# A change to a kernel

A Trainium2 kernel in raw Bass. Each change is traced through the code before it is run; then its result is given, and at the end why.

## The inputs

From the reference program:

~~~python
D_MODEL = 1024
BATCH = 1
SEQ = 512
DEPTH = 1
GRID_W = 64
PLE_DIM = 256
ATT_HEADS = 8
ATT_KV_HEADS = 2
HEAD_DIM = 128
Q_BLOCK = 128
ROPE_THETA = 10000.0
DN_HEADS = 8
DN_DK = 128
DN_DV = 128
CONV_K = 5
CHUNK = 64
EPS = 1e-6
ATT_W = ATT_HEADS * HEAD_DIM
KV_W = ATT_KV_HEADS * HEAD_DIM
DN_KW = DN_HEADS * DN_DK
DN_VW = DN_HEADS * DN_DV
IN_SIZES = (ATT_W, KV_W, KV_W, ATT_W,
            DN_KW, DN_KW, DN_VW, 2 * DN_HEADS, 2 * DN_HEADS, DN_VW,
            D_MODEL, D_MODEL)
IN_W = ATT_W + 2 * KV_W + ATT_W + 2 * DN_KW + DN_VW + 4 * DN_HEADS + DN_VW + 2 * D_MODEL
CTX_LEN = 256
GLA_HEADS = 4
GLA_DK = 64
GLA_DV = 128
GLA_WIDTH = GLA_HEADS * GLA_DV
GATE_RANK = 16
GATE_NORMALIZER = 16.0
POOL_WINDOWS = (2, 4, 8, 16)
POOL_GROUP = 128
POOL_WIDTH = POOL_GROUP * len(POOL_WINDOWS)
MIX_WIDTH = GLA_WIDTH + POOL_WIDTH
Q_COLS = GLA_HEADS * GLA_DK
K_COLS = GLA_HEADS * GLA_DK
V_COLS = GLA_WIDTH
G_COLS = GLA_WIDTH
A_COLS = 2 * GATE_RANK
OFF_K = Q_COLS
def setup_inputs(seed=0):
    out = dict(first_inputs(seed))
    for name, value in second_inputs(seed + 1).items():
        if name != "x":
            out[name + "_2"] = value
    return out
def setup_inputs(seed=0):
    import zlib
    import numpy as np
    out = dict(_drawn_inputs(seed))
    spreads = {}
    factors = {'q_norm': 7.639,
     'k_norm': 8.0,
     'ple_norm': 3.0,
     'norm1_g_2': 3.633,
     'b_decay_2': 3.991,
     'gla_norm_g_2': 23.201,
     'pool_scale_2': 15.747,
     'dn_norm': 5.037,
     'norm_post': 3.817,
     'norm2_g_2': 8.0}
    for name, (base, spread) in spreads.items():
        noise = np.random.default_rng([zlib.crc32(name.encode()), seed]).standard_normal(out[name].shape)
        drawn = base * np.exp(spread * noise) if base else spread * noise
        out[name] = __import__('jax').numpy.asarray(drawn.astype(out[name].dtype))
    for name, factor in factors.items():
        out[name] = (out[name] * factor).astype(out[name].dtype)
    return out
~~~

## The kernel

This version passes the check below. Parts that the changes do not touch are left out, as marked.

~~~python
from contextlib import ExitStack
import numpy as np
import concourse.bass as bass
from concourse import mybir
F32 = mybir.dt.float32
U32 = mybir.dt.uint32
ALU = mybir.AluOpType
ACT = mybir.ActivationFunctionType
AXX = mybir.AxisListType.X
P = 128
SEQ, DM = 512, 1024
NT = SEQ // P
KC = DM // P
EPS = 1e-6
HD = 128
NH, NKV = 8, 2
# ... lines 17 to 27 left out
NE, NG, EPG, DE = 32, 4, 8, 256
CAP = 64
# ... lines 30 to 35 stand in the diff
WC = 256
CK = 64
# ... lines 38 to 42 left out
C_BLE = C_DG + CK
C_BGE, C_BGT, C_BLT = C_BLE + P, C_BLE + 2 * P, C_BLE + 3 * P
C_EPS = C_BLE + 4 * P
C_IOTA = C_EPS + 4
C_TOK = C_IOTA + CAP
# ... lines 48 to 50 left out
C_N = C_SEL + 32
V_PRE, V_DN, V_N1, V_N2, V_GLA, V_PS, V_BADA, V_C, V_CC = 0, 8, 9, 17, 25, 26, 30, 78, 86
V_N = 94
def shape_constants():
# ... lines 55 to 71 left out
    c[:, C_BLT:C_BLT + P] = same & (p < f)
    c[:, C_EPS] = EPS
# ... lines 74 to 81 stand in the diff
    nf = HD // 4
    inv = (np.float32(ROPE_THETA) ** (-np.arange(nf, dtype=np.float32) / np.float32(nf))).astype(np.float32)
    t = np.arange(SEQ)
    ang = np.concatenate([(t // GRID_W).astype(np.float32)[:, None] * inv,
# ... lines 86 to 101 left out
class Lane:
    def __init__(self, eng, chain):
        self.eng, self.chain = eng, chain
        self.raised, self.followed = {}, {}
        self.i, self.per, self.at = None, {}, None
    def value(self, table, sem):
        n = table[sem]
        if self.i is None or not self.per.get((id(table), sem), 0):
            return n
        return self.i * self.per[(id(table), sem)] + n
    def did(self, ins, sem=None, also=()):
        sem = self.chain if sem is None else sem
        ins.then_inc(sem, 1)
        self.raised[sem] = self.raised.get(sem, 0) + 1
        self.eng.wait_ge(sem, self.value(self.raised, sem))
        for s in also:
            self.raise_(s)
    def go(self, ins, sem=None):
        sem = self.chain if sem is None else sem
        ins.then_inc(sem, 1)
        self.raised[sem] = self.raised.get(sem, 0) + 1
    def raise_(self, sem, n=1):
        self.raised[sem] = self.raised.get(sem, 0) + n
        self.eng.sem_inc(sem, n)
    def need(self, sem, n=1):
        self.followed[sem] = self.followed.get(sem, 0) + n
        self.eng.wait_ge(sem, self.value(self.followed, sem))
    def enter(self, i, raised, followed):
        self.i = i
        self.per = {}
        for s, n in raised.items():
            self.raised.setdefault(s, 0)
            self.per[(id(self.raised), s)] = n
        for s, n in followed.items():
            self.followed.setdefault(s, 0)
            self.per[(id(self.followed), s)] = n
        self.at = (dict(self.raised), dict(self.followed))
    def done(self):
        self.i, self.per = None, {}
    def leave(self, turns):
        for table, before in ((self.raised, self.at[0]), (self.followed, self.at[1])):
# ... lines 143 to 147 left out
def build(nc, a, out, dumps):
    ctx = ExitStack()
    with ctx:
        def sb(name, *shape):
            return ctx.enter_context(nc.sbuf_tensor(name, [P, *shape], F32))
        def sem(name):
            return ctx.enter_context(nc.semaphore(name))
        const = sb("const", C_N)
# ... lines 156 to 166 left out
        spare = const[:, C_EPS + 3:C_EPS + 4]
# ... lines 168 to 174 left out
        ss = small[:, 0:64]
# ... lines 176 to 189 left out
        arena = sb("arena", ARENA)
        top = [0]
        def at(off, *shape):
            n = int(np.prod(shape))
            assert off + n <= ARENA, (off, n)
            top[0] = off + n
            v = arena[:, off:off + n]
            if len(shape) == 1:
                return v
            names = "abcde"[:len(shape)]
            return v.rearrange(f"p ({' '.join(names)}) -> p {' '.join(names)}",
                               **{k: s for k, s in zip(names[1:], shape[1:])})
        K = 256
        hT = at(0, KC, SEQ)
        mixT = at(16 * K, KC, SEQ)
        B = 32 * K
# ... lines 206 to 217 left out
        top[0] = B + 76 * K
# ... lines 219 to 250 left out
        top[0] = D + 16 * K
# ... lines 252 to 315 left out
        top[0] = G + 2048
# ... lines 317 to 333 left out
        x3 = x1
        x3n = at(B, NT, DM)
        h3T = h2T
        rowf = at(B + 16 * K, DM)
# ... lines 338 to 349 left out
        rround = at(top[0], 2 * NT, ROUNDS)
        rfirst = at(top[0], NT, 2)
        rplaced = at(top[0], 2 * NT, CAP)
        rtok = at(top[0], NT, 2, NE)
# ... lines 354 to 357 left out
        sil = at(8 * K, 2, DE)
        hid = at(10 * K, 2, DE)
# ... lines 360 to 363 left out
        pick = at(top[0], NT, 2, NE)
        picked = at(top[0], NT, NE)
        ewt = at(top[0], NT, 2)
        slot_f = at(top[0], NT, 2)
# ... lines 368 to 374 stand in the diff
        ygat = at(top[0], 2, NT, DM)
# ... lines 376 to 394 stand in the diff
        names = """chain_v chain_s chain_p phase full_v free_v full_s free_s w_used ld_const ld_vecs ld_x ld_rope
            ld_gpar ld_res ld_p ld_ctx ld_small ld_rowf ld_wrt cols_ready silu_z xn_ready hT_ready
            rs_in rs_out atok_ready rope_ready qkT_ready negmax_ready probs_ready probsn_ready pT_ready
            oT_ready oz_ready ga_ready ga_step gg_ready gG_ready conv_ready silu_ready
            half_ready row_ready sq_ready on_ready dz_ready mixT_ready mo_ready
# ... lines 400 to 406 stand in the diff
        for n in """mix_kept kk_ready bx_ready be_ready bn_ready bsub_ready rhs_ready ex_ready e_ready cc_ready z_ready
                tte_ready tt_ready vb_ready r_ready vn_ready kdec_ready st_ready o_ready at_pre at_ready sum_ready qs_ready tap_ready rk_in rk_out bt_ready
                part_ready term_ready mid_ready held_ready add_ready raw_ready corner_ready gate_ready term_q_ready""".split():
# ... lines 410 to 418 stand in the diff
        weights, slot_group = [], []
        def stream(key, src, col, n):
            weights.append((key, src[:, col:col + n].rearrange("(c p) n -> p c n", p=P), src.shape[0] // P, n))
# ... lines 422 to 463 left out
        slot_of, before, turn_of, last = [], [], [], {}
        for end, many in slot_group:
            start = len(slot_of)
            for n in range(start, end):
# ... lines 468 to 471 left out
                last[k] = (n, turn_of[-1])
        wslot = [wslot01[:, 0, :], wslot01[:, 1, :], arena[:, ARENA - 2 * KC * WC:ARENA - KC * WC],
                 arena[:, ARENA - KC * WC:ARENA]]
        at_key = {key: n for n, (key, _, _, _) in enumerate(weights)}
# ... lines 476 to 485 stand in the diff
        def last_of(eng):
            eng.wait_ge(s["turns_ready"], 1)
            return eng.value_load(turns_u[0:1, 1:2], min_val=HALF - 1, max_val=ROUNDS * HALF - 1)
# ... lines 489 to 566 left out
        def scale_rows(eng, L, V, g):
            for x in range(2):
                o = inv_N[HX[x], g, :, :]
                b = inv_b[HX[x], g, :]
                rows_ = b.unsqueeze(2).broadcast_to([CK, 32, 32]) if x == g else b.unsqueeze(1).broadcast_to([CK, 32, 32])
# ... lines 572 to 585 left out
        def _(sp):
            issued = [0]
            def load(dst, src, name):
                sp.dma_start(dst, src).then_inc(s[name], 16)
            def stream_to(key):
                while True:
                    n = issued[0]
                    k, src, _, _ = weights[n]
                    if before[n] >= 0:
                        sp.wait_ge(s["w_used"], before[n] + 1)
                    sp.dma_start(slot_view(n), src).then_inc(s["ld_w", slot_of[n]], 16)
# ... lines 597 to 606 stand in the diff
                load(xt[:, t, :], a["x"][0, t * P:(t + 1) * P, :], "ld_x")
            load(const[:, :], a["c_masks"], "ld_const")
# ... lines 609 to 625 left out
            sp.wait_ge(s["phase"], 4 * 3)
# ... lines 627 to 638 left out
            sp.wait_ge(s["phase"], 4 * 4)
            load(bdec, a["b_decay_2"].rearrange("a d k -> a (d k)").partition_broadcast(P), "ld_small")
            sp.dma_start(gs_dram[0, :].rearrange("(c p) -> p c", p=P), gain[:, 16:24],
                         allow_slow_non_contiguous=True).then_inc(s["ld_gs"], 16)
            sp.dma_start(gs_dram[1, :].rearrange("(c p) -> p c", p=P), mod[:, 24:32, 0],
                         allow_slow_non_contiguous=True).then_inc(s["ld_gs"], 16)
            load(wpool, a["w_pool_2"][0].rearrange("g c d -> c g d"), "ld_small")
            for g in range(2):
                sp.dma_start(pm[:, g, :, :], a["c_pool"][:, g, :, :]).then_inc(s["ld_pm", g], 16)
            sp.wait_ge(s["wdec_zero"], 1)
# ... lines 649 to 653 left out
            for g in range(2, 4):
                sp.wait_ge(s["pool_used"], g - 1)
                sp.dma_start(pm[:, g % 2, :, :], a["c_pool"][:, g, :, :]).then_inc(s["ld_pm", g % 2], 16)
            stream_to(("wo2", 1))
            sp.wait_ge(s["ld_gs"], 32)
            load(gsp[:, :, :], gs_dram.rearrange("a (p c) -> p a c", p=P), "ld_gs")
            load(wrt[:, :, 0:4], a["w_router_group_2"][0].rearrange("(c p) n -> p c n", p=P), "ld_wrt")
            load(wrt[:, :, 4:36], a["w_router_expert_2"][0].rearrange("(c p) n -> p c n", p=P), "ld_wrt")
            wo2 = a["w_out_2"][0].rearrange("(c p) n -> p c n", p=P)
            sp.wait_ge(s["kst_ready"], NT + NTC)
            load(wo23[0], wo2[:, :, 2 * WC:3 * WC], "ld_small")
# ... lines 665 to 715 stand in the diff
            for name, ap in dumps:
                sp.dma_start(name, ap).then_inc(s["ld_out"], 16)
            sp.wait_ge(s["ld_out"], 16 * (NT + len(dumps)))
        @block.tensor
        def _(pe):
# ... lines 721 to 725 left out
            def bank(r):
                n = jobs[r]
                if n >= 4:
                    pe.wait_ge(s["free_" + r], n - 3)
                jobs[r] += 1
                return banks[r][:, n % 4, :]
            def slot(key):
# ... lines 733 to 737 left out
            def used(n=1):
# ... lines 739 to 810 left out
            def turn_chunks(v):
# ... lines 812 to 815 left out
                m.then_inc(s["full_s"], 1)
# ... lines 817 to 820 left out
            def ada_rows():
                w = slot(("ada", ada[0]))
                strips(bank("s"), csilu, w, WC).then_inc(s["full_s"], 1)
                used()
                ada[0] += 1
            def ada_turn():
# ... lines 827 to 831 left out
                m.then_inc(s["full_s"], 1)
# ... lines 833 to 848 left out
            strips(bank("s"), w, hT, SEQ).then_inc(s["full_s"], 1)
# ... lines 850 to 1132 left out
            for b in range(2):
# ... lines 1134 to 1137 left out
                if b == 0:
                    pe.wait_ge(s["ld_small"], 16 * 10)
                    L.need(s["a2_ready"], 2)
                    for t in range(NT + NTC):
                        mm(bank("v"), a2T[:, t * P:(t + 1) * P], wdec, start=True, stop=True)\
                            .then_inc(s["full_v"], 1)
            L.need(s["p2_ready"], 2 * NT)
            for g in range(4 + 1):
                if g < 4:
                    pe.wait_ge(s["ld_pm", g % 2], 16 * (g // 2 + 1))
                    o = bank("v")
                    product(o, [(p2[:, k, g * P:(g + 1) * P], pm[:, g % 2, k, :]) for k in range(NT)])\
                        .then_inc(s["full_v"], 1)
                    pe.drain().then_inc(s["pool_used"], 1)
                if g >= 1:
                    L.need(s["mT_ready"])
                    o = bank("s")
                    mm(o, wpool[:, g - 1, :], pmT[:, (g - 1) % 2, :], start=True, stop=True)\
                        .then_inc(s["full_s"], 1)
            phase(5)
            L.need(s["la_ready"], NT + NTC)
            for d in range(2):
                for m2 in range(2):
# ... lines 1161 to 1164 left out
                    m.then_inc(s["full_s"], 1)
# ... lines 1166 to 1168 left out
                    m.then_inc(s["full_s"], 1)
            for t in range(NT + NTC):
# ... lines 1171 to 1174 left out
                m.then_inc(s["full_s"], 1)
            L.need(s["kst_ready"], NT + NTC)
            L.need(s["k2_ready"])
            for n in range(12):
                for d in range(2):
# ... lines 1180 to 1187 left out
                    m.then_inc(s["full_v"], 1)
                if n % 2 == 0 and n < 2 * H2:
# ... lines 1190 to 1197 left out
                    for hh in range(2):
                        m[hh].then_inc(s["full_v"], 1)
            for c0 in (0, 4):
# ... lines 1201 to 1204 left out
                m.then_inc(s["full_v"], 1)
            L.need(s["sc_ready"], 2 * H2)
            L.need(s["sprev_ready"])
            for m2 in range(2):
# ... lines 1209 to 1220 left out
                for hh in range(2):
                    m[hh].then_inc(s["full_s"], 1)
            pe.drain().then_inc(s["gla_used"], 1)
# ... lines 1224 to 1237 left out
            m.then_inc(s["full_s"], 1)
            first = [bank("v") for _ in range(4)]
# ... lines 1240 to 1244 left out
            for h in range(H2):
                hq = slice(h * 32, (h + 1) * 32)
                mm(bank("s"), fold[hq, 0:1].broadcast_to([32, P]), rr[hq, :], start=True, stop=True)\
                    .then_inc(s["full_s"], 1)
            L.need(s["cat_ready"], 8)
            for b in range(4):
                for c in range(4):
                    m = mm(first[b][:, 0:WC], catT[:, c, 0:P], wo2[b][:, c, :], start=False, stop=(c == 3))
                m.then_inc(s["full_v"], 1)
# ... lines 1254 to 1267 left out
            mm(o[:, 0:NT * NE], ones, ahead[:, 0:NT * NE], start=False, stop=True)
            mm(o[:, NT * NE:(NT + 1) * NE], ones, ahead[:, NT * NE:], start=True, stop=True)\
                .then_inc(s["full_v"], 1)
            o = bank("v")
# ... lines 1272 to 1278 stand in the diff
            m.then_inc(s["full_v"], 1)
            for c0 in (0, 4):
                o = bank("v")
                for c in range(4):
# ... lines 1283 to 1358 stand in the diff
            seen = [0]
            A = nc.scalar.activation
            def full():
                L.need(s["full_s"])
                seen[0] += 1
                return pss[:, (seen[0] - 1) % 4, :]
            def evict(dst, n, sig, func=ACT.Copy, **kw):
                b = full()
                src = b[:, 0:n]
                if len(dst.shape) == 3:
                    src = src.rearrange("p (a b) -> p a b", b=dst.shape[2])
# ... lines 1370 to 1384 left out
            def turned(dst, t, gains, shifts):
                b = full()
                for c in range(4, KC):
                    o, src = dst[:, c, t * P:(t + 1) * P], b[:, (c - 4) * P:(c - 3) * P]
# ... lines 1389 to 1413 left out
            def corner_of(u, dst, func):
                act.wait_ge(s["full_v"], SEVEN_JOB[u] + 1)
# ... lines 1416 to 1430 left out
            for u in range(3):
                hold_first(u, held_q)
                if u == 0:
                    act.wait_ge(s["full_v"], SEVEN_JOB[u] + 1)
                    L.did(A(corner_t(atok, u, 0, 0), seven_bank(u, 0), ACT.Copy), s["corner_ready"])
                hold_third(u, held_q)
                if u:
                    act.wait_ge(s["full_v"], SEVEN_JOB[u] + 1)
# ... lines 1439 to 1677 left out
            q0 = seen[0]
            def silu_of(k, job):
                L.need(s["full_s"])
                L.need(s["sil_used"])
                L.did(A(sil[:, k, :], pss[:, (q0 + job) % 4, 0:DE], ACT.Silu), None, [s["sil_ready"]])
            def hid_turned(k, job):
# ... lines 1684 to 1706 stand in the diff
        def _(pool):
            L = Lane(pool, s["chain_p"])
# ... lines 1709 to 1718 left out
            def diagonal(n):
# ... lines 1720 to 1723 left out
                src = TT32[:, g, q * 8:(q + 1) * 8, :].unsqueeze(2).broadcast_to([P, NH, 2, 32])
# ... lines 1725 to 1764 left out
            def last_part(u, part):
                a12 = slot_view(seven_slots(u)[0])[:, 4:8, :]
                if u:
                    pool.wait_ge(s["full_v"], SEVEN_JOB[u - 1] + 2)
# ... lines 1769 to 1783 left out
            pool.wait_ge(s["full_s"], score_job[6 * NT - 1] + 1)
# ... lines 1785 to 1836 left out
            nc.gpsimd.memset(wdec, 0.0).then_inc(s["wdec_zero"], 1)
            phase(5)
# ... lines 1839 to 1853 stand in the diff
                pool.sem_inc(s["icol_ready"], -1)
            L.need(s["index_ready"])
# ... lines 1856 to 1864 stand in the diff
                gather(k)
            L.need(s["index_ready"])
            last = last_of(pool)
# ... lines 1868 to 1874 stand in the diff
                    pool.wait_ge(s["xe_ready"], i * 4 + (2 * k + 6))
                    list_rows(icol, k, index[:, bass.ds(i * 2 + (k + 4), 1)])
# ... lines 1877 to 1880 left out
            for k in range(2):
                pool.wait_ge(s[f"xg_k{k}"], last * 16 + 32)
                pool.wait_ge(s[f"st_y{k}"], last * 16 + 32)
        @block.vector
        def _(dve):
# ... lines 1886 to 1888 left out
            def full():
                L.need(s["full_v"])
                seen[0] += 1
                return psv[:, (seen[0] - 1) % 4, :]
# ... lines 1893 to 1901 left out
            def mul(o, x, y, *sig):
                L.did(V.tensor_tensor(o, x, y, ALU.mult), *sig)
            def add(o, x, y, *sig):
                L.did(V.tensor_tensor(o, x, y, ALU.add), *sig)
# ... lines 1906 to 2001 left out
            L.did(V.tensor_copy(gb[:, :, :], b[:, 0:NT * 32].rearrange("p (t n) -> p t n", t=NT)), s["free_v"])
            for i in range(NH * NT + 1):
                if i < NH * NT:
                    dve.wait_ge(s["full_s"], score_job[i] + 1)
# ... lines 2006 to 2289 left out
                L.did(V.tensor_copy(v2[:, NT + t, 0:256], b[:, 0:256]), s["free_v"])
# ... lines 2291 to 2300 left out
                    L.did(V.tensor_copy(v2[:, t, b2 * 256:(b2 + 1) * 256], b[:, 0:256]), s["free_v"])
# ... lines 2302 to 2359 left out
                L.did(V.tensor_copy(gtrow[:, c0:c0 + 512], b), s["free_v"])
# ... lines 2361 to 2366 left out
            for h in range(H2):
                dve.wait_ge(s["full_s"], S_NORM + H2)
# ... lines 2369 to 2375 left out
                L.did(V.tensor_copy(lg[:, t, :], b[:, 0:NG + NE]), s["free_v"])
# ... lines 2377 to 2419 left out
            L.did(V.tensor_tensor(lexp[:, :, NG], e2, e1, ALU.subtract), s["lg_ready"])
# ... lines 2421 to 2442 left out
            L.did(V.tensor_tensor(rplaced, along(slf, CAP), places, ALU.is_equal), s["first_ready"])
            L.did(V.tensor_reduce(tmax[:, 2:3], b[:, NT * NE:(NT + 1) * NE], AXX, ALU.max), s["free_v"])
            L.did(V.tensor_copy(ycol, spare.broadcast_to([P, 2])))
            L.did(V.tensor_tensor(rpast, along(slf, ROUNDS - 1), over(rthr, 2 * NT), ALU.is_ge))
            L.did(V.tensor_reduce(rnd, rpast, AXX, ALU.add))
            fst = rfirst.rearrange("p t k -> p (t k)")
            L.did(V.scalar_tensor_tensor(fst, rnd, float(-CAP), slf, ALU.mult, ALU.add))
# ... lines 2450 to 2463 stand in the diff
                mul(tok_at[:, t], rtok[:, t].unsqueeze(2).broadcast_to([P, 2, ROUNDS, NE]),
                    rround[:, 2 * t:2 * t + 2, :].unsqueeze(3).broadcast_to([P, 2, ROUNDS, NE]), s["table_ready"])
            L.did(V.tensor_scalar(tmax[:, 8:8 + ROUNDS], iota[:, 0:ROUNDS], float(CAP), tmax[:, 2:3], ALU.mult, ALU.is_lt))
# ... lines 2467 to 2486 stand in the diff
                    cs = slice(h * 512, (h + 1) * 512)
# ... lines 2488 to 2531 stand in the diff
    import concourse.bacc as bacc
    from concourse.bass_utils import run_bass_kernel_spmd
# ... lines 2534 to 2542 left out
~~~

## The check

Each version is built for the chip and then run in the instruction-level simulator with its race detector on. The run must end, and the outputs must be finite and agree with the reference within bounds. A version can fail by a data race, a semaphore race, a deadlock, NaN or inf, wrong values, a read of memory that it has not written, or a refusal by the build. The simulator fills memory that was never written with NaN and refuses most reads of bytes that still belong to an earlier tile. The race detector takes semaphore waits and drains, with what follows from them, as order. Queue order serves between TensorE's matmuls and transposes, except in the row-tile case below; on another engine it does not order a compute instruction's write after an earlier compute instruction's read, whatever the distance. It also counts as data races, when nothing orders them, two engines on one PSUM bank and 32-partition quadrant, reads included; two matmuls from different row tiles of one tiling mode into one bank and quadrant; and two Pool instructions in which different Q7 cores both read or both write the same 16 partitions, the cores being counted from each operand's start partition. A wait on an engine's compute instruction covers its earlier compute instructions. Most reads of SBUF or PSUM bytes last written under another tensor's name are refused, padding included.

## Change 1, to the kernel above

~~~diff
--- before.py
+++ after.py
@@ -30,6 +30,7 @@
 ROUNDS = SEQ // CAP
 NOWHERE = 4 * SEQ
 NP = 16
+RING = 3
 O_AQ, O_AK, O_AV, O_AZ = 0, 1024, 1280, 1536
 O_DQ, O_DB, O_DZ, O_GA, O_GD = 2560, 5632, 5664, 6688, 7712
 O2_Q, O2_K, O2_V, O2_G, O2_A, O2_P = 0, 256, 512, 1024, 1536, 1568
@@ -74,8 +75,8 @@
     c[:, C_EPS + 1] = HD * EPS
     c[:, C_EPS + 2] = 1.0
     c[:, C_IOTA:C_IOTA + CAP] = np.arange(CAP)
-    c[:, C_EPS + 3] = np.where(i < P - 1, NOWHERE, 2 * SEQ)
-    c[:, C_TOK:C_TOK + 2 * NT] = p + P * (np.arange(2 * NT) // 2) + SEQ * (np.arange(2 * NT) % 2) - NOWHERE
+    c[:, C_EPS + 3] = np.where(i < P - 1, NOWHERE, SEQ)
+    c[:, C_TOK:C_TOK + 2 * NT] = p + P * (np.arange(2 * NT) // 2) - NOWHERE
     c[:, C_LT:C_LT + P] = p < f
     c[:, C_REV:C_REV + EPG] = EPG - np.arange(EPG)
     c[:, C_SEL:C_SEL + 32] = p % 32 == np.arange(32)[None, :]
@@ -368,7 +369,7 @@
         tmax = at(top[0], 16)
         turns_u = at(top[0], 2).bitcast(U32)
         index = at(top[0], ROUNDS * NP + 4).bitcast(U32)
-        y_index = at(top[0], ROUNDS * NP).bitcast(U32)
+        w_slot = at(top[0], ROUNDS * NP)
         icol = at(top[0], 2).bitcast(U32)
         ycol = at(top[0], 2).bitcast(U32)
         zero = arow[:, 0, 0:P]
@@ -376,19 +377,22 @@
         Y = top[0] - 2 * NT * DM
         after_ygat = top[0]
         tok_at = at(0, NT, 2, ROUNDS, NE)
+        wgt_at = at(top[0], NT, 2, ROUNDS, NE)
         win = [win01[:, 0], win01[:, 1], wslot01[:, :, :].rearrange("p a (c n) -> p (a c) n", n=2 * DE),
-               at(Y, KC, 2 * DE)]
+               at(Y, KC, 2 * DE), at(B, KC, 2 * DE), at(B + 32 * K, KC, 2 * DE)]
+        top[0] = Y + KC * 2 * DE
         wout = [wout01[:, 0], wout01[:, 1], at(top[0], 2, DM), at(top[0], 2, DM)]
         assert top[0] <= after_ygat
         top[0] = after_ygat
-        row_f = at(top[0], ROUNDS * NP)
-        row_k = at(top[0], ROUNDS * NP)
+        wpick = at(top[0], NT, 2, NE)
         tround = at(top[0], NT, 2)
+        wout += [at(top[0], 2, DM), at(16 * K, 2, DM)]
+        dummy = const[:, 0:DM]
         def scratch(name, *shape):
             return nc.dram_tensor(name, list(shape), F32, kind="Internal").ap()
         xn_dram = scratch("xn_dram", SEQ + 1, DM)
         mix_dram = scratch("mix_dram", P * KC * SEQ)
-        y_dram = scratch("y_dram", 2 * SEQ + 1, DM)
+        x3_dram = scratch("x3_dram", SEQ + 1, DM)
         gs_dram = scratch("gs_dram", 2, DM)
         psv = ctx.enter_context(nc.psum_tensor("psv", [P, 4, 512], F32))
         pss = ctx.enter_context(nc.psum_tensor("pss", [P, 4, 512], F32))
@@ -400,7 +404,7 @@
             x1_ready x1T_ready pinT_ready sg_ready x2_ready mod_ready h2_ready hc_ready p2_ready mT_ready
             k2_ready a2_ready absz_ready lz_ready la_ready bexp_ready qb_ready kexp_ready kst_ready
             sprev_ready sc_ready o2_ready sq2_ready rt2_ready cat_ready x3_ready h3_ready lg_ready
-            lexp_ready ld_out win_used wout_used ld_gs yb_ready hidT_ready sil_ready hid_ready out_ready picked_ready icol_ready xn_saved gla_used first_ready
+            lexp_ready ld_out win_used wout_used ld_gs yb_ready hidT_ready sil_ready hid_ready out_ready picked_ready icol_ready rows_saved gla_used first_ready
             table_ready index_ready xg_k0 xg_k1 xe_ready st_y0 st_y1
             turns_ready sil_used pool_used csilu_zero wdec_zero dbp_ready""".split()
         s = {n: sem(n) for n in names}
@@ -410,9 +414,10 @@
             s[n] = sem(n)
         for k in range(4):
             s["ld_w", k] = sem(f"ld_w{k}")
-            s["ygat_ready", k] = sem(f"ygat_ready{k}")
+            s["x3_back", k] = sem(f"x3_back{k}")
         for k in range(2):
             s["ld_pm", k] = sem(f"ld_pm{k}")
+        for k in range(RING):
             s["ld_win", k] = sem(f"ld_win{k}")
             s["ld_wout", k] = sem(f"ld_wout{k}")
         w1, w2 = a["w_in"][0], a["w_in_2"][0]
@@ -476,10 +481,12 @@
         def slot_view(n):
             _, _, kc, m = weights[n]
             return wslot[slot_of[n]][:, 0:kc * m].rearrange("p (c n) -> p c n", c=kc)
-        win_src = a["w_expert_in_2"][0].rearrange("(i k) (p c) n -> i k p c n", k=4, p=P)
-        wout_src = a["w_expert_out_2"][0].rearrange("(i k) (p c) n -> i k p c n", k=4, p=P)
-        win_next, wout_next = win_src[1:NE // 4], wout_src[1:NE // 4]
+        win_src = a["w_expert_in_2"][0].rearrange("(x i) (p c) n -> i x p c n", x=2, p=P)
+        wout_src = a["w_expert_out_2"][0].rearrange("(x i) (p c) n -> i x p c n", x=2, p=P)
         HALF = NP // 2
+        def ring_turn(n):
+            return n % RING, n // RING + 1
+        per_slot = [len(range(k, NP, RING)) for k in range(RING)]
         def rounds_of(eng):
             eng.wait_ge(s["turns_ready"], 1)
             return eng.value_load(turns_u[0:1, 0:1], min_val=1, max_val=ROUNDS)
@@ -597,10 +604,16 @@
                     issued[0] += 1
                     if k == key:
                         return
-            def load_win(k, w_in):
-                sp.dma_start(win[k], w_in).then_inc(s["ld_win", k // 2], 16)
-            def load_wout(k, w_out):
-                sp.dma_start(wout[k], w_out).then_inc(s["ld_wout", k // 2], 16)
+            def load_win(n, x):
+                k = n % RING
+                sp.dma_start(win[2 * k + x], win_src[n % NP, x]).then_inc(s["ld_win", k], 16)
+            def load_wout(n, x):
+                k = n % RING
+                sp.dma_start(wout[2 * k + x], wout_src[n % NP, x]).then_inc(s["ld_wout", k], 16)
+            def save(t):
+                sp.wait_ge(s["x3_ready"], t + 1)
+                load(xn_dram[t * P:(t + 1) * P, :], x3n[:, t, :], "rows_saved")
+                load(x3_dram[t * P:(t + 1) * P, :], x3[:, t, :], "rows_saved")
             def rows(dst, row, src, n):
                 sp.dma_start(dst[row:row + n, :], src.rearrange("(r n) -> r n", n=P)).then_inc(s["ld_vecs"], 16)
             for t in range(NT):
@@ -665,51 +678,56 @@
             sp.wait_ge(s["sprev_ready"], 1)
             load(wo23[1], wo2[:, :, 3 * WC:4 * WC], "ld_small")
             sp.wait_ge(s["gla_used"], 1)
-            for k in range(2):
-                load_win(k, win_src[0, k])
+            for x in range(2):
+                load_win(0, x)
+            load_wout(2, 0)
+            for t in range(NT - 1):
+                save(t)
             sp.wait_ge(s["phase"], 4 * 6)
+            for x in range(2):
+                load_wout(0, x)
+            save(NT - 1)
+            for rows_ in (xn_dram, x3_dram):
+                load(rows_[SEQ:, :].rearrange("o (p n) -> (o p) n", p=KC), zero[0:KC, :], "rows_saved")
+            for x in range(2):
+                load_win(1, x)
+            for x in range(2):
+                load_wout(1, x)
+            sp.wait_ge(s["lg_ready"], 1)
+            sp.wait_ge(s["rows_saved"], 2 * 16 * (NT + 1))
+            for x in range(2):
+                load_win(2, x)
             load(rowf, a["final_norm_g_2"].rearrange("(a n) -> a n", a=1).partition_broadcast(P), "ld_rowf")
-            for t in range(NT):
-                sp.wait_ge(s["x3_ready"], t + 1)
-                load(xn_dram[t * P:(t + 1) * P, :], x3n[:, t, :], "xn_saved")
-                if t == NT - 2:
-                    for k in range(2):
-                        load_wout(k, wout_src[0, k])
-            load(xn_dram[SEQ:, :].rearrange("o (p n) -> (o p) n", p=KC), zero[0:KC, :], "xn_saved")
-            for k in range(2, 4):
-                load_win(k, win_src[0, k])
-            for k in range(2, 4):
-                load_wout(k, wout_src[0, k])
+            sp.wait_ge(s["index_ready"], 3)
+            load_wout(2, 1)
             rounds = rounds_of(sp)
             with sp.Fori(0, rounds) as r:
-                def next_win(n, slot, src):
-                    sp.wait_ge(s["win_used"], r * NP + n)
+                def next_win(n, used):
+                    sp.wait_ge(s["win_used"], r * NP + used)
                     for x in range(2):
-                        load_win(2 * slot + x, src[2 * slot + x])
-                def next_wout(n, slot, src):
-                    sp.wait_ge(s["wout_used"], r * NP + n)
+                        load_win(n, x)
+                def next_wout(n, used):
+                    sp.wait_ge(s["wout_used"], r * NP + used)
                     for x in range(2):
-                        load_wout(2 * slot + x, src[2 * slot + x])
-                next_win(1, 0, win_src[1])
-                with sp.Fori(0, HALF - 2) as i:
-                    next_win(i * 2 + 2, 1, win_next[i])
-                    next_wout(i * 2 + 1, 0, wout_next[i])
-                    next_win(i * 2 + 3, 0, win_src[2:HALF][i])
-                    next_wout(i * 2 + 2, 1, wout_next[i])
-                next_win(NP - 2, 1, win_src[HALF - 1])
-                next_wout(NP - 3, 0, wout_src[HALF - 1])
-                next_wout(NP - 2, 1, wout_src[HALF - 1])
+                        load_wout(n, x)
+                next_win(RING, 1)
+                for n in range(RING + 1, NP):
+                    next_win(n, n - RING + 1)
+                    next_wout(n - 1, n - RING)
+                next_wout(NP - 1, NP - RING)
                 with sp.If(r + 1 < rounds):
-                    next_win(NP - 1, 0, win_src[0])
-                    next_wout(NP - 1, 0, wout_src[0])
-                    next_win(NP, 1, win_src[0])
-                    next_wout(NP, 1, wout_src[0])
+                    for k in range(RING):
+                        used = max(n for n in range(NP) if n % RING == k) + 1
+                        sp.wait_ge(s["win_used"], r * NP + used)
+                        for x in range(2):
+                            sp.dma_start(win[2 * k + x], win_src[k, x]).then_inc(s["ld_win", k], 16)
+                        sp.wait_ge(s["wout_used"], r * NP + used)
+                        for x in range(2):
+                            sp.dma_start(wout[2 * k + x], wout_src[k, x]).then_inc(s["ld_wout", k], 16)
             for k in range(2):
-                sp.wait_ge(s[f"st_y{k}"], rounds * (NP // 2 * 16) + 16)
-            for t in range(NT):
-                for k in range(2):
-                    sp.dma_start(ygat[:, k, t, :], y_dram[k * SEQ + t * P:k * SEQ + (t + 1) * P, :])\
-                        .then_inc(s["ygat_ready", t], 16)
+                sp.wait_ge(s[f"st_y{k}"], rounds * (HALF * 16) + 16)
+            for t in range(NT):
+                sp.dma_start(x3[:, t, :], x3_dram[t * P:(t + 1) * P, :]).then_inc(s["x3_back", t], 16)
             for t in range(NT):
                 sp.wait_ge(s["out_ready"], t + 1)
                 sp.dma_start(out[0, t * P:(t + 1) * P, :], x3[:, t, :]).then_inc(s["ld_out"], 16)
@@ -1272,7 +1290,7 @@
             L.need(s["first_ready"])
             for t in range(NT):
                 for k in range(2):
-                    slots = rtok[:, t, k, :].rearrange("p (i x) -> p i x", x=2)
+                    slots = rtok[:, t, k, :].rearrange("p (x i) -> p i x", x=2)
                     for x in range(2):
                         m = mm(o[x * CAP:(x + 1) * CAP, 0:NP], rplaced[:, 2 * t + k, :], slots[:, :, x],
                                start=(t == 0 and k == 0), stop=(t == NT - 1 and k == 1))
@@ -1283,76 +1301,81 @@
                     m = mm(o[:, c * P:(c + 1) * P], mod[:, 40 + c0 + c, 0:1].broadcast_to([P, P]), ident,
                            start=True, stop=True)
                 m.then_inc(s["full_v"], 1)
-            o = bank("v")
-            for t in range(NT):
-                L.need(s["table_ready"])
-                for k in range(2):
-                    slots = tok_at[:, t, k, :, :].rearrange("p r (i x) -> p (r i) x", x=2)
-                    for x in range(2):
-                        m = mm(o[x * CAP:(x + 1) * CAP, 0:ROUNDS * NP], rplaced[:, 2 * t + k, :], slots[:, :, x],
-                               start=(t == 0 and k == 0), stop=(t == NT - 1 and k == 1))
-            m.then_inc(s["full_v"], 1)
+            for table in (tok_at, wgt_at):
+                o = bank("v")
+                for t in range(NT):
+                    L.need(s["table_ready"])
+                    for k in range(2):
+                        for x in range(2):
+                            m = mm(o[x * CAP:(x + 1) * CAP, 0:ROUNDS * NP], rplaced[:, 2 * t + k, :],
+                                   table[:, t, k, :, x * NP:(x + 1) * NP], start=(t == 0 and k == 0),
+                                   stop=(t == NT - 1 and k == 1))
+                m.then_inc(s["full_v"], 1)
             def turn_xg(o, k, h):
                 for c in range(4):
                     m = tr(o[:, c * P:(c + 1) * P], xg[:, k, h * 4 + c::KC], ident)
                 m.then_inc(s["full_v"], 1)
-            def first_half(o, k):
+            def first_half(o, k, w):
                 for c in range(KC):
                     for x in range(2):
                         m = mm(o[x * CAP:(x + 1) * CAP, :], xe[:, k, c, x * CAP:(x + 1) * CAP],
-                               win[2 * k + x][:, c, :], start=(c == 0), stop=(c == KC - 1))
+                               win[2 * w + x][:, c, :], start=(c == 0), stop=(c == KC - 1))
                 m.then_inc(s["full_s"], 1)
                 pe.drain().then_inc(s["win_used"], 1)
             def turn_hid(o, k):
                 for c in range(2):
                     m = tr(o[:, c * P:(c + 1) * P], hid[:, k, c::2], ident)
                 m.then_inc(s["full_s"], 1)
-            def second_half(banks_, k):
+            def second_half(banks_, k, w):
                 for c0, o in zip((0, 512), banks_):
                     for c in range(2):
                         for x in range(2):
                             m = mm(o[x * CAP:(x + 1) * CAP, :], hidT[:, k, c, x * CAP:(x + 1) * CAP],
-                                   wout[2 * k + x][:, c, c0:c0 + 512], start=(c == 0), stop=(c == 1))
+                                   wout[2 * w + x][:, c, c0:c0 + 512], start=(c == 0), stop=(c == 1))
                     m.then_inc(s["full_v"], 1)
                 pe.drain().then_inc(s["wout_used"], 1)
-            for k in range(2):
-                pe.wait_ge(s[f"xg_k{k}"], 16)
-                for h in range(2):
-                    turn_xg(bank("v"), k, h)
             assert jobs["s"] % 4 == S_MOE, jobs["s"]
-            pe.wait_ge(s["ld_win", 0], 32)
-            pe.wait_ge(s["xe_ready"], 2)
-            first_half(bank("s"), 0)
             v0, s0 = jobs["v"], jobs["s"]
-            last = last_of(pe)
-            def vbank(i, k):
-                pe.wait_ge(s["free_v"], i * 8 + (v0 + k - 3))
-                return psv[:, (v0 + k) % 4, :]
-            def sbank(i, k):
-                pe.wait_ge(s["free_s"], i * 4 + (s0 + k - 3))
-                return pss[:, (s0 + k) % 4, :]
-            with pe.Fori(0, last) as i:
-                for k in range(2):
-                    pe.wait_ge(s["ld_win", 1 - k], i * 32 + (32 + 32 * k))
-                    pe.wait_ge(s["xe_ready"], i * 4 + (2 * k + 4))
-                    first_half(sbank(i, 2 * k), 1 - k)
-                    pe.wait_ge(s[f"xg_k{k}"], i * 16 + 32)
+            rounds = rounds_of(pe)
+            with pe.Fori(0, rounds) as r:
+                round_v, round_s = [0], [0]
+                def vbank():
+                    n = v0 + round_v[0]
+                    round_v[0] += 1
+                    pe.wait_ge(s["free_v"], r * (4 * NP) + (n - 3))
+                    return psv[:, n % 4, :]
+                def sbank():
+                    n = s0 + round_s[0]
+                    round_s[0] += 1
+                    pe.wait_ge(s["free_s"], r * (2 * NP) + (n - 3))
+                    return pss[:, n % 4, :]
+                def turn_pair(n):
+                    k = n % 2
+                    pe.wait_ge(s[f"xg_k{k}"], r * (HALF * 16) + 16 * (n // 2 + 1))
                     for h in range(2):
-                        turn_xg(vbank(i, 4 * k + h), k, h)
-                    pe.wait_ge(s["hid_ready"], i * 2 + (k + 1))
-                    turn_hid(sbank(i, 2 * k + 1), k)
-                    pe.wait_ge(s["ld_wout", k], i * 32 + 32)
-                    pe.wait_ge(s["hidT_ready"], i * 2 + (k + 1))
-                    second_half((vbank(i, 4 * k + 2), vbank(i, 4 * k + 3)), k)
-            pe.wait_ge(s["ld_win", 1], last * 32 + 32)
-            pe.wait_ge(s["xe_ready"], last * 4 + 4)
-            first_half(sbank(last, 0), 1)
-            for k in range(2):
-                pe.wait_ge(s["hid_ready"], last * 2 + (k + 1))
-                turn_hid(sbank(last, k + 1), k)
-                pe.wait_ge(s["ld_wout", k], last * 32 + 32)
-                pe.wait_ge(s["hidT_ready"], last * 2 + (k + 1))
-                second_half((vbank(last, 2 * k), vbank(last, 2 * k + 1)), k)
+                        turn_xg(vbank(), k, h)
+                def first(n):
+                    w, turn_ = ring_turn(n)
+                    pe.wait_ge(s["ld_win", w], r * (32 * per_slot[w]) + 32 * turn_)
+                    pe.wait_ge(s["xe_ready"], r * (2 * NP) + 2 * (n + 1))
+                    first_half(sbank(), n % 2, w)
+                def second(n):
+                    k = n % 2
+                    w, turn_ = ring_turn(n)
+                    pe.wait_ge(s["hid_ready"], r * NP + (n + 1))
+                    turn_hid(sbank(), k)
+                    pe.wait_ge(s["ld_wout", w], r * (32 * per_slot[w]) + 32 * turn_)
+                    pe.wait_ge(s["hidT_ready"], r * NP + (n + 1))
+                    second_half((vbank(), vbank()), k, w)
+                turn_pair(0)
+                turn_pair(1)
+                first(0)
+                for n in range(NP):
+                    if n + 1 < NP:
+                        first(n + 1)
+                    if n + 2 < NP:
+                        turn_pair(n + 2)
+                    second(n)
         @block.scalar
         def _(act):
             L = Lane(act, s["chain_s"])
@@ -1684,23 +1707,19 @@
                 L.need(s["full_s"])
                 L.did(A(hidT[:, k, :, :], pss[:, (q0 + job) % 4, 0:2 * P].rearrange("p (c n) -> p c n", c=2),
                         ACT.Copy), None, [s["hidT_ready"], s["free_s"]])
-            silu_of(0, 0)
-            raised = {s["sil_ready"]: 2, s["hidT_ready"]: 2, s["free_s"]: 2, s["chain_s"]: 4}
-            followed = {s["full_s"]: 4, s["sil_used"]: 2}
-            last = last_of(act)
-            with act.Fori(0, last) as i:
-                L.enter(i, raised, followed)
-                for k in range(2):
-                    silu_of(1 - k, 2 * k + 1)
-                    hid_turned(k, 2 * k + 2)
+            raised = {s["sil_ready"]: NP, s["hidT_ready"]: NP, s["free_s"]: NP, s["chain_s"]: 2 * NP}
+            followed = {s["full_s"]: 2 * NP, s["sil_used"]: NP}
+            rounds = rounds_of(act)
+            with act.Fori(0, rounds) as r:
+                L.enter(r, raised, followed)
+                silu_of(0, 0)
+                for n in range(NP):
+                    if n + 1 < NP:
+                        silu_of((n + 1) % 2, 2 * n + 1)
+                    hid_turned(n % 2, 2 * n + (2 if n + 1 < NP else 1))
                 L.leave(0)
-            L.enter(last, raised, followed)
-            silu_of(1, 1)
-            for k in range(2):
-                hid_turned(k, k + 2)
-            L.done()
-            for t in range(NT):
-                act.wait_ge(s["x3_ready"], NT + t + 1)
+            for t in range(NT):
+                act.wait_ge(s["x3_back", t], 16)
                 L.did(A(ygat[:, 0, t, :], x3[:, t, :], ACT.Square, accum_out=ss[:, t:t + 1]), s["sq_ready"])
                 L.did(A(ss[:, t:t + 1], ss[:, t:t + 1], ACT.Sqrt, bias=eps, scale=1.0 / DM), s["rs_out"])
         @block.gpsimd
@@ -1839,15 +1858,15 @@
             pool.sem_inc(s["phase"])
             pool.wait_ge(s["phase"], 4 * 6)
             L.did(nc.gpsimd.memset(xg, 0.0))
-            pool.wait_ge(s["xn_saved"], 16 * (NT + 1))
+            pool.wait_ge(s["rows_saved"], 2 * 16 * (NT + 1))
             def gather(k):
                 nc.gpsimd.indirect_dma_start(
                     xg[:, k, :], None, xn_dram, bass.IndirectOffsetOnAxis(icol[:, k:k + 1], 0),
                     bounds_check=SEQ, oob_is_err=False).then_inc(s[f"xg_k{k}"], 16)
             def scatter(k, rows_):
                 nc.gpsimd.indirect_dma_start(
-                    y_dram, bass.IndirectOffsetOnAxis(ycol[:, k:k + 1], 0), rows_, None,
-                    bounds_check=2 * SEQ, oob_is_err=False).then_inc(s[f"st_y{k}"], 16)
+                    x3_dram, bass.IndirectOffsetOnAxis(ycol[:, k:k + 1], 0), rows_, None,
+                    bounds_check=SEQ, oob_is_err=False, compute_op=ALU.add).then_inc(s[f"st_y{k}"], 16)
             def list_rows(col, k, rows_):
                 nc.gpsimd.tensor_copy(col[:, k:k + 1], rows_).then_inc(s["icol_ready"], 1)
                 pool.wait_ge(s["icol_ready"], 1)
@@ -1856,9 +1875,9 @@
             for k in range(2):
                 list_rows(icol, k, index[:, k:k + 1])
                 gather(k)
-            scatter(0, x3n[:, 0, :])
+            scatter(0, dummy)
             pool.wait_ge(s["st_y0"], 16)
-            scatter(1, x3n[:, 0, :])
+            scatter(1, dummy)
             for k in range(2):
                 pool.wait_ge(s["xe_ready"], 2 * k + 2)
                 list_rows(icol, k, index[:, k + 2:k + 3])
@@ -1868,7 +1887,7 @@
             def result(i, k):
                 pool.wait_ge(s["yb_ready"], i * 2 + (k + 1))
                 pool.wait_ge(s[f"st_y{1 - k}"], i * 16 + (16 + 16 * k))
-                list_rows(ycol, k, y_index[:, bass.ds(i * 2 + k, 1)])
+                list_rows(ycol, k, index[:, bass.ds(i * 2 + k, 1)])
                 scatter(k, yb[:, k, :])
             with pool.Fori(0, last) as i:
                 for k in range(2):
@@ -2450,14 +2469,8 @@
             L.did(V.tensor_tensor(rround, along(rnd, ROUNDS), over(iota[:, 0:ROUNDS], 2 * NT), ALU.is_equal))
             def list_tokens(c0, c1):
                 b = full()
-                L.did(V.tensor_scalar(row_f[:, c0:c1], b[:, c0:c1], float(NOWHERE), spare, ALU.add, ALU.min), s["free_v"])
-                L.did(V.tensor_scalar(row_k[:, c0:c1], row_f[:, c0:c1], float(SEQ), float(-SEQ), ALU.is_ge, ALU.mult))
-                add(row_k[:, c0:c1], row_k[:, c0:c1], row_f[:, c0:c1])
-                if c0:
-                    L.did(V.tensor_copy(y_index[:, c0:c1], row_f[:, c0:c1]))
-                L.did(V.tensor_copy(index[:, c0:c1], row_k[:, c0:c1]), s["index_ready"])
-                if not c0:
-                    L.did(V.tensor_copy(y_index[:, c0:c1], row_f[:, c0:c1]))
+                L.did(V.tensor_scalar(index[:, c0:c1], b[:, c0:c1], float(NOWHERE), spare, ALU.add, ALU.min),
+                      s["index_ready"], [s["free_v"]])
             list_tokens(0, NP)
             L.did(V.tensor_tensor(rplaced, along(fst, CAP), places, ALU.is_equal))
             for t in range(NT):
@@ -2467,20 +2480,26 @@
             L.did(V.tensor_reduce(tmax[:, 3:4], tmax[:, 8:8 + ROUNDS], AXX, ALU.add))
             L.did(V.tensor_scalar(turns_u[:, 1:2], tmax[:, 3:4], float(HALF), -1.0, ALU.mult, ALU.add))
             L.did(V.tensor_copy(turns_u[:, 0:1], tmax[:, 3:4]), s["turns_ready"])
-            L.did(V.tensor_scalar(index[:, ROUNDS * NP:], spare.broadcast_to([P, 4]), float(-SEQ), None, ALU.add))
+            L.did(V.tensor_copy(index[:, ROUNDS * NP:], spare.broadcast_to([P, 4])))
             for c0 in (0, 512):
                 b = full()
                 L.did(V.tensor_copy(rowg[:, c0:c0 + 512], b), s["free_v"])
             list_tokens(NP, ROUNDS * NP)
             dve.wait_ge(s["ld_gs"], 48)
+            mul(wpick, pick, ewt.unsqueeze(3).broadcast_to([P, NT, 2, NE]))
+            for t in range(NT):
+                mul(wgt_at[:, t], wpick[:, t].unsqueeze(2).broadcast_to([P, 2, ROUNDS, NE]),
+                    rround[:, 2 * t:2 * t + 2, :].unsqueeze(3).broadcast_to([P, 2, ROUNDS, NE]), s["table_ready"])
+            b = full()
+            L.did(V.tensor_copy(w_slot, b[:, 0:ROUNDS * NP]), s["free_v"], [s["index_ready"]])
             def to_xe(b, k, h):
                 o = xe[:, k, h * 4:h * 4 + 4, :]
                 mul(o, by4(b), spread(gsp[:, 0, h * 4:h * 4 + 4]), s["free_v"])
                 add(o, o, spread(gsp[:, 1, h * 4:h * 4 + 4]), s["xe_ready"])
-            def hidden(k, job):
+            def hidden(k, job, w):
                 L.need(s["sil_ready"])
-                L.did(V.tensor_tensor(hid[:, k, :], pss[:, (s0 + job) % 4, DE:2 * DE], sil[:, k, :], ALU.mult),
-                      s["hid_ready"], [s["free_s"], s["sil_used"]])
+                L.did(V.scalar_tensor_tensor(hid[:, k, :], pss[:, (s0 + job) % 4, DE:2 * DE], w, sil[:, k, :],
+                                             ALU.mult, ALU.mult), s["hid_ready"], [s["free_s"], s["sil_used"]])
             def gated(k, job):
                 for h in range(2):
                     L.need(s["full_v"])
@@ -2488,44 +2507,40 @@
                     mul(yb[:, k, cs], psv[:, (q0 + job + h) % 4, :], rowg[:, cs], s["free_v"],
                         [s["yb_ready"]] if h else [])
             L.raise_(s["sil_used"], 2)
-            for k in range(2):
-                for h in range(2):
-                    to_xe(full(), k, h)
             q0, s0 = seen[0], S_MOE
-            hidden(0, 0)
-            raised = {s["hid_ready"]: 2, s["free_v"]: 8, s["free_s"]: 2, s["sil_used"]: 2, s["xe_ready"]: 4,
-                      s["yb_ready"]: 2}
-            followed = {s["full_v"]: 8, s["sil_ready"]: 2}
-            last = last_of(dve)
-            with dve.Fori(0, last) as i:
-                L.enter(i, raised, followed)
-                for k in range(2):
-                    hidden(1 - k, 2 * k + 1)
+            raised = {s["hid_ready"]: NP, s["free_v"]: 4 * NP, s["free_s"]: NP, s["sil_used"]: NP, s["xe_ready"]: 2 * NP,
+                      s["yb_ready"]: NP}
+            followed = {s["full_v"]: 4 * NP, s["sil_ready"]: NP}
+            rounds = rounds_of(dve)
+            with dve.Fori(0, rounds) as r:
+                L.enter(r, raised, followed)
+                round_v = [0]
+                def vjob():
+                    round_v[0] += 1
+                    return round_v[0] - 1
+                def turned_pair(n):
                     for h in range(2):
                         L.need(s["full_v"])
-                        to_xe(psv[:, (q0 + 4 * k + h) % 4, :], k, h)
-                    dve.wait_ge(s[f"st_y{k}"], i * 16 + 16)
-                    gated(k, 4 * k + 2)
+                        to_xe(psv[:, (q0 + vjob()) % 4, :], n % 2, h)
+                turned_pair(0)
+                turned_pair(1)
+                hidden(0, 0, w_slot[:, bass.ds(r * NP, 1)])
+                for n in range(NP):
+                    k = n % 2
+                    if n + 1 < NP:
+                        hidden(1 - k, 2 * n + 1, w_slot[:, bass.ds(r * NP + (n + 1), 1)])
+                    if n + 2 < NP:
+                        turned_pair(n + 2)
+                    dve.wait_ge(s[f"st_y{k}"], r * (HALF * 16) + (16 + 16 * (n // 2)))
+                    gated(k, vjob())
+                    vjob()
                 L.leave(0)
-            L.enter(last, raised, followed)
-            hidden(1, 1)
-            for k in range(2):
-                dve.wait_ge(s[f"st_y{k}"], last * 16 + 16)
-                gated(k, 2 * k)
-            L.done()
             dve.wait_ge(s["ld_rowf"], 16)
-            for t in range(NT + 1):
-                if t < NT:
-                    dve.wait_ge(s["ygat_ready", t], 32)
-                    for k in range(2):
-                        L.did(V.scalar_tensor_tensor(x3[:, t, :], ygat[:, k, t, :], ewt[:, t, k:k + 1], x3[:, t, :],
-                                                     ALU.mult, ALU.add), s["x3_ready"] if k else None)
-                if t:
-                    L.need(s["rs_out"])
-                    r = ss[:, t - 1:t]
-                    L.did(V.reciprocal(r, r))
-                    L.did(V.scalar_tensor_tensor(x3[:, t - 1, :], x3[:, t - 1, :], r, rowf, ALU.mult, ALU.mult),
-                          s["out_ready"])
+            for t in range(NT):
+                L.need(s["rs_out"])
+                r = ss[:, t:t + 1]
+                L.did(V.reciprocal(r, r))
+                L.did(V.scalar_tensor_tensor(x3[:, t, :], x3[:, t, :], r, rowf, ALU.mult, ALU.mult), s["out_ready"])
 _OUT = (1, SEQ, DM)
 DUMP = []
 def kernel(**inputs):
~~~

### Trace

1. Hunks in order.
- Constants: `RING = 3`; `C_EPS + 3` becomes NOWHERE or SEQ; `C_TOK` loses its k term.
- Buffers: `w_slot` replaces `y_index`. New are `wgt_at`, `wpick`, `win[4..5]`, `wout[4..5]`, `dummy` and `x3_dram`.
- Semaphores: `rows_saved`, `x3_back`, three `ld_win` and three `ld_wout`.
- Expert sources: pairing becomes (i, i+16).
- SP: row saves, a three-deep ring, and `x3` read back.
- PE: `(x i)` slots, a weight table, one round per loop trip.
- ACT, Pool, DVE: per-round loops, accumulating scatter, weight applied in `hidden`, new tail.

2. Indices. An empty slot sums to 0, plus 2048, min `spare`: 2048 on partitions 0..126 and 512 on partition 127. A real slot gives p + 128t, below 512. `bounds_check=SEQ` skips 2048, so only partition 127 can name row 512. Does the accumulating scatter repeat a row? The Trainium skill's DMA page says duplicates in one accumulate lose additions. A duplicate token would need experts i and i+16. With EPG = 8 these lie in different groups, and `lexp[:, :, NG]` holding one `e2 - e1` beside NG group terms points to two experts of one chosen group. The selection lines are left out; the printed shape supports distinct rows.

3. Are scatters ordered with each other? Dummy 0 finishes (`st_y0` 16) before dummy 1. `result(i, 0)` waits `st_y1` at 16i+16 and `result(i, 1)` waits `st_y0` at 16i+32. Each scatter therefore follows the complete previous one. Pool waits `rows_saved` at 160, which is five loads each to two DRAM tensors, zero rows included. `dummy` adds constants only to row 512, never read back.

4. Layout, in K = 256 words. `tok_at` is 2048 words, 0..8K, and sets `top[0]`, so `wgt_at` lands at 8K..16K, over `sil` (8K) and `hid` (10K). Could `sil` be written while PE reads `wgt_at`? `silu_of(0, 0)` needs `first_half(0)`, issued after the weight-table matmuls, so no. `win[3]` spans Y..Y+16K and `wout[2..3]` Y+16K..Y+32K; ygat is 32K and the assert holds. `win[4]` covers B..B+16K, exactly `x3n`; `rowf` starts at B+16K. Its load waits `lg_ready` (logits finished) and 160 of `rows_saved`, and Pool's scatter no longer reads `x3n`. The occupants of B+32K, 16K and the high end holding `wout[4]` are in left-out lines.

5. Tables. DVE raises `table_ready` four times for tokens and four for weights; PE needs four and four. V jobs on PE: slots, two gate rows, tokens, weights. DVE takes `full()` for list one, two `rowg`, list two, `w_slot`: same order. `index_ready` reaches 1, 2, 3; Pool uses 1 and 2, SP uses 3. `index[:, 128:132]` is written before the second. `wpick` reads `pick` and `ewt`; every DVE line from the list hunk onward that could write them is printed and none does, so they precede it.

6. Ring loads. Slots 0, 1, 2 hold 6, 5, 5 turns per round. Round 0: n=0 waits `ld_win0` 32; n=3 waits 64 and is loaded after `win_used` 1; n=15 waits 192 and is loaded after `win_used` 13, so n=12 is finished. `next_wout(14, 12)` follows n=11 and `next_wout(15, 13)` follows n=12. Next round: slot 0 reloads after 16, slot 1 after 14, slot 2 after 15; PE then waits 192+32, 160+32, 160+32. Each two-load group is complete before its slot is reissued.

7. S jobs. f0=0, f1=1, h0=2, f2=3, h1=4, and so on to f15=29, h14=30, h15=31. ACT uses 2n+1 and 2n+2, with 31 for the last; DVE uses 2n+1. All match. `free_s` has two raisers: can PE take a bank early? At f3 (job 5, bank of f1), `second(1)` already waited `hid_ready` 2, so f1 was read. At round 1 f1 (job 33, bank of f15), `hid_ready` 16 was waited; f2 reuses h15's bank after `hidT_ready` 16. Bank reads are ordered by those waits.

8. V jobs. Pairs 0 and 1 use 4, pairs 2..15 use 28, seconds use 32: 64, a multiple of 4, equal to `free_v` and `full_v` of 4*NP. DVE takes pairs 0, 1, then pair n+2 and gated n, PE's order. ACT chain: 32 = 2*NP.

9. Could Pool's unchanged loop lock at a round boundary? Pair 16 is gathered at i=6, k=0 after `xe_ready` 30, so PE's round 1 wait `xg_k0` 144 is met. At i=7, k=0 Pool waits 34, needing `turned_pair(0)` of round 1. DVE reaches it after `gated(15)`, whose `st_y1` wait is 128: the dummy plus n=1..13, all issued by i=6. Then Pool scatters n=15. In the final round the largest `xe_ready` wait is 32R, which DVE supplies. No cycle.

10. Reuse. `xe[k]` for pair n+2 is written after `hidden(n)`, hence after first n. `hid` reuse follows ACT's turned copy through `sil_ready`. `hidT` reuse follows `full_s` of a turn issued behind the earlier second. `yb[k]` waits `16 + 16*(n//2)`, the scatter two back.

11. Operand of `hidden`: PSUM is in0 only, `sil` and weight are in SBUF, so one PSUM tensor. `w_slot[:, bass.ds(r * NP + (n + 1), 1)]` is a pointer scalar at a register-held address. The Trainium skill does not say whether a scalar may take one; dynamic slices elsewhere are tensor operands. The rhs `[P, 8, 16]` against a 128-column output has matching counts.

12. Tail. SP waits both `st_y` at 128*rounds+16, reloads `x3`; ACT waits `x3_back`, squares into ygat after every expert read, and `rs_out` carries order to DVE. `rowf` has its wait. Neither `rs_out`, `sq_ready` nor `chain_v` is in the per-round tables, so a missing `done()` does not alter their values. `leave` is partly left out.

13. SP's early saves wait only on `x3_ready`, and the phase semaphore counts four engines without SP, so they block nobody.

14. Forecast: the printed counts, slots and orders close. The riskiest new access is the accumulating scatter into `x3_dram`, closed by `pool.wait_ge(s[f"st_y{1 - k}"], ...)` and the (i, i+16) pairing. Remaining doubt lies in hidden overlaps of the new weight slots and the dynamic pointer scalar. A pass is expected.

Verdict before the run: it passes the check (chance of passing: 73 in 100).

### Result

The version passed the check. It also gave the right result on a Trainium2 chip.

## Why change 1 passed

A near version failed with a data race:

~~~text
RaceCondition: Single-core race (core 0)
READ(arena) without proper synchronization with prior op WRITE(arena) that updates ld_wout2 to 32, but this READ only waited on ld_wout2 >= 0. The prior op is SDMA packets on HWDGE queue of SP (qSPDynamicHW) engines 0,1,2,3,4,5,6,7,8,9,10,11,12,13,14,15 (#160 on engine 0).
Prior Instruction I-312 :  SP DMACopy wait:S[index_ready]>=2 out=[dt.float32@arena_set+4096:[[44100, 128], [1, 2048]]] in=[dt.float32@w_expert_out_2_set+4718592:[[2048, 128], [1, 2048]]] queue=qSPDynamicHW mode=Copy oob_is_err=True cce_op=AluOpType.bypass single_packet=False ant_dge_precooked=True  update:S[ld_wout2]+=16
[cut]
~~~

From that version to this one:

~~~diff
--- before.py
+++ after.py
@@ -699,5 +699,5 @@
                 load_win(2, x)
             load(rowf, a["final_norm_g_2"].rearrange("(a n) -> a n", a=1).partition_broadcast(P), "ld_rowf")
-            sp.wait_ge(s["index_ready"], 2)
+            sp.wait_ge(s["index_ready"], 3)
             load_wout(2, 1)
             rounds = rounds_of(sp)
@@ -2492,5 +2492,5 @@
                     rround[:, 2 * t:2 * t + 2, :].unsqueeze(3).broadcast_to([P, 2, ROUNDS, NE]), s["table_ready"])
             b = full()
-            L.did(V.tensor_copy(w_slot, b[:, 0:ROUNDS * NP]), s["free_v"])
+            L.did(V.tensor_copy(w_slot, b[:, 0:ROUNDS * NP]), s["free_v"], [s["index_ready"]])
             def to_xe(b, k, h):
                 o = xe[:, k, h * 4:h * 4 + 4, :]
~~~

The sharpest risk is `wout[5]`, created by `wout += [at(top[0], 2, DM), at(16 * K, 2, DM)]`: an SP DMA fills 2048 words of reused arena at word 4096 while DVE and PE may still be building the weight table.

In the near version I-312 is that load. Its output is `arena_set+4096`, and its input offset 4718592 is 18 × 262144, so expert 18, which is `load_wout(2, 1)`. It waited only for `index_ready` 2, raised when the second token list is written. The `wpick` product, the four `wgt_at` products, the weight matmuls and the `w_slot` copy come later. The message shows a READ of the arena not ordered after I-312. The reader is cut off; likely it is one of those operations, on an operand living there, whose placement is not printed.

Here `L.did(V.tensor_copy(w_slot, ...), s["free_v"], [s["index_ready"]])` raises 3 only after the copy has completed. That copy waited for `full_v` of the last weight matmul, and DVE's earlier products precede it, so `sp.wait_ge(s["index_ready"], 3)` puts every table read before the load. PE's later `ld_wout` wait orders the reads of the new weights. The ordering rule comes from the check and the message.

The trace in hindsight. The forecast was right. The deciding facts were only half joined. Step 5 noted "`index_ready` reaches 1, 2, 3; Pool uses 1 and 2, SP uses 3", but did not say that the third raise guards `load_wout(2, 1)`. Step 4 left the tenants of "B+32K, 16K and the high end" to left-out lines, and 16K is the address in the near version's message; here the wait closes it. Step 14 put the greatest risk on the scatter instead. Step 2 rested on an inferred expert selection, and step 11 on an open question about a register-addressed pointer scalar. The build and simulator pass settle that the scalar is accepted, and the chip result supports it for this input. The ring and job counts in steps 6 to 9 recount correctly.

To carry over. When a DMA prefetch is placed in reused arena space, check that its wait covers the last read of every table built just before it, not only the first result of that build, even when the tenant's address is not printed.
